# A change to a kernel

A Trainium2 kernel in raw Bass. Each change is traced through the code before it is run; then its result is given, and at the end why.

## The inputs

From the reference program:

~~~python
D_MODEL = 1024
BATCH = 1
SEQ = 1024
DEPTH = 2
CTX_LEN = 256
GRID_W = 64
N_MIXERS = 3
EPS = 1e-6
CONV_WIDTH = 31
HEAD_DIM = 64
N_Q_HEADS = D_MODEL // HEAD_DIM
N_KV_HEADS = N_Q_HEADS // 4
Q_PER_KV = N_Q_HEADS // N_KV_HEADS
WINDOW = 128
ATTN_BLOCK = 128
ROPE_BASE = 10000.0
GMLP_CHUNK = 128
GMLP_WIDTH = 2 * D_MODEL
GMLP_GROUP_DIM = 128
GMLP_GROUPS = GMLP_WIDTH // GMLP_GROUP_DIM
FFN_DIM = 2816
FFN_CONV_WIDTH = 3
kernel_name = "hybrid_interleaved_conv_swa_gmlp_dit"
_drawn_inputs = setup_inputs
def setup_inputs(seed: int = 0) -> dict:
    key = jax.random.key(seed)
    keys = jax.random.split(key, 32)
    ks = [keys[i] for i in range(32)]
    counter = [0]
    def nrm(shape, s):
        k = ks[counter[0]]
        counter[0] += 1
        return jax.random.normal(k, shape, jnp.float32) * s
    D = D_MODEL
    n_a = len(range(0, DEPTH, N_MIXERS))
    n_b = len(range(1, DEPTH, N_MIXERS))
    n_c = len(range(2, DEPTH, N_MIXERS))
    qkv_dim = (N_Q_HEADS + 2 * N_KV_HEADS) * HEAD_DIM
    return {
        "x": nrm((BATCH, SEQ, D), 1.0),
        "c": nrm((BATCH, D), 1.0),
        "ctx": nrm((BATCH, CTX_LEN, D), 1.0),
        "c_ctx": nrm((D,), 1.0),
        "ada_w": nrm((DEPTH, D, 6 * D), 0.5 * D ** -0.5),
        "ada_b": nrm((DEPTH, 6 * D), 0.02),
        "norm_g": 1.0 + nrm((DEPTH, 4, D), 0.02),
        "ffn_w_up": nrm((DEPTH, D, 2 * FFN_DIM), D ** -0.5),
        "ffn_conv_w": nrm((DEPTH, FFN_CONV_WIDTH, 2 * FFN_DIM), FFN_CONV_WIDTH ** -0.5),
        "ffn_conv_b": nrm((DEPTH, 2 * FFN_DIM), 0.02),
        "ffn_w_down": nrm((DEPTH, FFN_DIM, D), FFN_DIM ** -0.5),
        "cm_w_in": nrm((n_a, D, 2 * D), D ** -0.5),
        "cm_b_in": nrm((n_a, 2 * D), 0.02),
        "cm_dw_w": nrm((n_a, CONV_WIDTH, D), CONV_WIDTH ** -0.5),
        "cm_dw_b": nrm((n_a, D), 0.02),
        "cm_ln_g": 1.0 + nrm((n_a, D), 0.02),
        "cm_ln_b": nrm((n_a, D), 0.02),
        "cm_w_out": nrm((n_a, D, D), D ** -0.5),
        "cm_b_out": nrm((n_a, D), 0.02),
        "attn_w_qkv": nrm((n_b, D, qkv_dim), D ** -0.5),
        "attn_sink": nrm((n_b, N_Q_HEADS), 0.5),
        "attn_w_o": nrm((n_b, N_Q_HEADS * HEAD_DIM, D), D ** -0.5),
        "gm_w_in": nrm((n_c, D, 2 * GMLP_WIDTH), D ** -0.5),
        "gm_b_in": nrm((n_c, 2 * GMLP_WIDTH), 0.02),
        "gm_ln_g": 1.0 + nrm((n_c, GMLP_WIDTH), 0.02),
        "gm_ln_b": nrm((n_c, GMLP_WIDTH), 0.02),
        "gm_w_s": nrm((n_c, GMLP_GROUPS, GMLP_CHUNK, GMLP_CHUNK), GMLP_CHUNK ** -0.5),
        "gm_b_s": 1.0 + nrm((n_c, GMLP_GROUPS, GMLP_CHUNK), 0.02),
        "gm_w_out": nrm((n_c, GMLP_WIDTH, D), GMLP_WIDTH ** -0.5),
    }
def setup_inputs(seed=0):
    import zlib
    import numpy as np
    out = dict(_drawn_inputs(seed))
    spreads = {}
    factors = {'norm_g': 3.151,
     'ffn_conv_b': 5.347,
     'cm_b_in': 7.487,
     'cm_dw_b': 4.276,
     'cm_ln_g': 7.075,
     'cm_ln_b': 7.895,
     'cm_b_out': 4.562,
     'attn_sink': 64.0}
    for name, (base, spread) in spreads.items():
        noise = np.random.default_rng([zlib.crc32(name.encode()), seed]).standard_normal(out[name].shape)
        drawn = base * np.exp(spread * noise) if base else spread * noise
        out[name] = __import__('jax').numpy.asarray(drawn.astype(out[name].dtype))
    for name, factor in factors.items():
        out[name] = (out[name] * factor).astype(out[name].dtype)
    return out
~~~

## The kernel

This version passes the check below. Parts that the changes do not touch are left out, as marked.

~~~python
from contextlib import ExitStack
import numpy as np
import concourse.bass as bass
from concourse import mybir
ALU = mybir.AluOpType
ACT = mybir.ActivationFunctionType
F32 = mybir.dt.float32
F32R = mybir.dt.float32r
BF16 = mybir.dt.bfloat16
AX_X = mybir.AxisListType.X
ds = bass.ds
P = 128
D = 1024
KT = D // P
LAT, CTX = 1024, 256
TOK = LAT + CTX
FFN = 2816
FT = FFN // P
CW = 31
PAD = CW // 2
# ... lines 21 to 24 left out
BLK = 128
# ... lines 26 to 29 left out
N_MOD = 48
ADA_FIRST = 8
ADA_A, ADA_B, ADA_GAP, ADA_JOIN = 8, 24, 40, 42
GA, MIX, HALF, MIX1 = 660, 644, 640, 516
GB, MIXB = TOK - GA, TOK - MIX
ZA = PAD + MIX + PAD
ZB0 = MIX - PAD
ZC = LAT - ZB0 + PAD
ZB = ZC + CTX + PAD
# ... lines 39 to 46 left out
    at = 0
# ... lines 48 to 56 left out
def stream_units():
    at, out = 0, {}
# ... lines 59 to 64 left out
def plan():
    glu_a, glu_b = dict(t0=0, n=GA), dict(t0=GA, n=GB)
    mix_a, mix_b = dict(t0=0, n=MIX), dict(t0=MIX, n=MIXB)
    A, B = dict(t0=0, n=HALF), dict(t0=HALF, n=HALF)
    A1, B1, C1 = dict(t0=0, n=512), dict(t0=512, n=512), dict(t0=LAT, n=CTX)
    pre_gb = dict(kind="pre", layer=0, which=0, chunk=glu_b, w=GB, t="T", hosted=True)
    ln_a = dict(kind="ln", chunk=mix_a, hosted=True)
    ln_b = dict(kind="ln", chunk=mix_b, hosted=True, steps=6)
    join_b = dict(kind="join", layer=0, chunk=mix_b, w=HALF, t0=HALF, y="zB", sq=24, sums=21, updates=8, hosted=True)
# ... lines 74 to 80 stand in the diff
          dict(kind="glu", chunk=glu_b, pairs=8, units=[("glu", 0, 8)], ada=ADA_B, host=ln_a), ln_a,
          dict(kind="cm", chunk=mix_a, pairs=4, units=[("cm_out", 0, 4)], y="zA", sq=0, sums=0),
# ... lines 83 to 138 stand in the diff
    for x in ph:
        for name, _, n in x.get("units", []):
            if x["kind"] != "ffn":
# ... lines 142 to 148 left out
def backbone(nc, xT, wstream, adastream, vec, consts, bconsts, rope, out):
    ph, n_pairs, pair_tiles = plan()
    assert len(pair_tiles) == n_pairs
    with ExitStack() as ctx:
        at = [(nc.sbuf_base + 31) // 32 * 32]
# ... lines 154 to 158 left out
        def sb(name, shape, dt, offset):
            return nc.alloc_sbuf_tensor_at(name, shape, dt, offset=offset)
# ... lines 161 to 169 left out
        a_hi = sb("a_hi", [P, KT, GA], F32R, rX)
        a_lo = sb("a_lo", [P, KT, GA], F32R, rX + KT * GA * 4)
        ada_first = sb("ada_first", [P, ADA_FIRST, KT, 2 * P], F32, rX)
        assert 4 * ADA_FIRST * KT * 2 * P <= rAcc - rX
        zA = sb("zA", [P, KT, ZA], F32, rZA)
        zB = sb("zB", [P, KT, ZB], F32, rZB)
# ... lines 176 to 178 left out
        ug, uv, cg, cv = u_both[:, 0], u_both[:, 1], cgv[:, 0], cgv[:, 1]
# ... lines 180 to 182 left out
        T = sb("T", [P, KT, GA], F32, rT)
# ... lines 184 to 193 left out
        rB, rQ, rO, rR = rX + 42240, rX + 110976, rX + 94592, rX + 127360
        o32 = sb("o32", [P, KT, 512], F32, rO)
        rb = [sb(f"rb{j}", [P, 512], F32, rO + 8192 + 2048 * j) for j in range(2)]
# ... lines 197 to 202 stand in the diff
        rope_sb = sb("rope_sb", [P, 2, LAT], F32, rR)
        pT = sb("pT", [P, 5, QPK * BLK], F32, rR)
        wide = {"zA": zA, "zB": zB, "T": T, "y4": sb("y4", [P, KT, 516], F32, rB),
# ... lines 206 to 215 left out
        def wide_ap(name, w):
            if name == "T" and w == GB:
                return t_gb[:]
            return wide[name][:, :, 0:w]
        rms = sb("rms", [P, GA], F32, take(GA * 4))
# ... lines 221 to 223 left out
        mod = [sb(f"mod{l}", [P, 2, 48], F32, take(384)) for l in range(2)]
# ... lines 225 to 228 left out
        ones, ident, rot = (cst[:, i, :] for i in range(3))
        b_ident, mask_left, mask_right = (bcst[:, i, :] for i in range(3))
        PS = ctx.enter_context(nc.psum_tensor("PS", [P, 8, 512], F32))
        def sem(name):
            return ctx.enter_context(nc.semaphore(name))
        loaded = [sem(f"loaded{j}") for j in range(2)]
        hi_ready, lo_ready = sem("hi_ready"), sem("lo_ready")
        unit_done, evacuated = sem("unit_done"), sem("evacuated")
# ... lines 237 to 240 left out
        const_loaded, rope_loaded = sem("const_loaded"), sem("rope_loaded")
        h_loaded = [sem(f"h_loaded{n}") for n in range(2)]
        eps_set, pad_set = sem("eps_set"), sem("pad_set")
        norm_step = sem("norm_step")
        squared, summed, y_scaled, h_updated = sem("squared"), sem("summed"), sem("y_scaled"), sem("h_updated")
        in_normed, in_modulated, in_hi, in_lo = sem("in_normed"), sem("in_modulated"), sem("in_hi"), sem("in_lo")
# ... lines 247 to 250 left out
        zh_done, zl_done, y_added = sem("zh_done"), sem("zl_done"), sem("y_added")
        rot_done, rope_step = sem("rot_done"), sem("rope_step")
        k_hi, k_lo = sem("k_hi"), sem("k_lo")
        v_turned, v_stored = sem("v_turned"), sem("v_stored")
# ... lines 255 to 261 left out
        def above_zero(value):
            return not isinstance(value, int) or value > 0
# ... lines 264 to 284 left out
        def parted(ap2, w):
            return ap2.rearrange("p (a b) -> p a b", a=n_parts(w))
        def slot(j, w):
            a = n_parts(w)
            return PS[:, 2 * j:2 * j + a, 0:w // a]
# ... lines 290 to 301 left out
        def wide_rms(ap, w):
            return ap.unsqueeze(1).to_broadcast([P, KT, w])
        def two_rms(w):
            return rms[:, 0:w].unsqueeze(1).to_broadcast([P, 2, w])
        def conv_out(k):
            return zA[:, k, 0:MIX] if k < KT else zB[:, k - KT, 0:MIXB]
        def ring(x, k):
# ... lines 309 to 314 left out
            return acc[:, k % 2, 0:x.get("w", x["chunk"]["n"])]
        def ring_free(x, k):
            slots = dict(zA=8, zB=2, yA=4, yB=2, y4=8)[x["y"]]
# ... lines 318 to 323 stand in the diff
            if x["y"] == "yA":
                return t_wo[:, 2 * m:2 * m + 2]
            return (cgv if m % 2 == 0 else acc)[:, :, 0:HALF]
# ... lines 327 to 336 left out
        def _(sp):
# ... lines 338 to 385 left out
        def _(act):
            A = nc.scalar.activation
            def split(q, j):
                if isinstance(q, int) and q >= n_pairs:
                    return
                act.wait_ge(loaded[j], 16 * q + 16)
                if above_zero(2 * q + j - 1):
                    act.wait_ge(unit_done, 2 * q + j - 1)
                nt = tiles_of_pair(q)
                A(w_hi[:, j, 0:nt], raw[:, j, 0:nt], ACT.Copy).then_inc(hi_ready, 1)
# ... lines 396 to 400 left out
            def squares(x, src, t):
                if above_zero(x["s"]):
                    act.wait_ge(norm_step, x["s"])
                if above_zero(x["n"]):
                    act.wait_ge(in_lo, 4 * x["n"])
                A(t, src, ACT.Square).then_inc(norm_step, 1)
            def root(s, w, bank=4):
                act.wait_ge(norm_step, s)
                A(two(rms[:, 0:w], w), misc(w, bank), ACT.Sqrt, bias=eps_t[:]).then_inc(norm_step, 1)
            def chunk_of(x):
                return x["chunk"]["t0"], x.get("w", x["chunk"]["n"])
            def pre_squares(x):
                t0, w = chunk_of(x)
# ... lines 414 to 425 stand in the diff
                act.wait_ge(in_normed, 4 * n + m + 1)
                if m == 0:
                    act.wait_ge(mod_ready, 6 if layer else 2 + 2 * which)
                for k in range(2):
                    for o, width, cnd in segments(t0, w):
                        md = mod[layer][:, cnd, 24 * which:24 * which + 24]
                        f = 2 * m + k
                        last = A(tiles[:, k, o:o + width], tiles[:, k, o:o + width], ACT.Identity,
                                 scale=md[:, 8 + f:9 + f], bias=md[:, f:f + 1])
                last.then_inc(in_modulated, 1)
            def high_part(n, m, tiles):
                act.wait_ge(in_modulated, 4 * n + m + 1)
                A(a_hi[:, 2 * m:2 * m + 2, 0:tiles.shape[2]], tiles, ACT.Copy).then_inc(in_hi, 1)
            def pre_tiles(x, m, last_reader):
# ... lines 440 to 442 left out
                if m == 0 and above_zero(2 * last_reader):
                    act.wait_ge(unit_done, 2 * last_reader)
                high_part(x["n"], m, tiles)
            def post_squares(x):
                w = x["chunk"]["n"]
                if "after_ffn" in x:
                    act.wait_ge(y_added, x["d"])
                else:
                    act.wait_ge(evacuated, 2 * x["q"])
                squares(x, wide_ap(x["y"], w), wide_ap(x["t"], w))
            def store(x):
# ... lines 454 to 459 stand in the diff
                A(ring(x, k)[:, 0:x["w"]], h[:, k, x["t0"]:x["t0"] + x["w"]], ACT.Square).then_inc(squared, 1)
            def ln_silu(x, m):
                act.wait_ge(in_normed, 4 * x["n"] + m + 1)
# ... lines 463 to 465 left out
            def y_square(x, k):
                if above_zero(ring_free(x, k)):
                    act.wait_ge(summed, x["sums"] + ring_free(x, k))
                w = x["chunk"]["n"]
                A(ring(x, k)[:, 0:w], wide[x["y"]][:, k, 0:w], ACT.Square).then_inc(squared, 1)
            def cm_units(x):
                q0, w = x["q"], x["chunk"]["n"]
# ... lines 473 to 485 left out
            for x in ph:
# ... lines 487 to 537 left out
                        tiles = t_gb if host["kind"] == "pre" else t_mix
# ... lines 539 to 608 left out
                if kind == "ffn":
# ... lines 610 to 617 left out
                    for gi, (f0, nf) in enumerate(groups):
# ... lines 619 to 698 left out
                        def down(i, q=q, p=p, d=d, gi=gi, nf=nf):
                            q = q + i
                            for j in range(2):
# ... lines 702 to 720 left out
                                else:
# ... lines 722 to 725 left out
                                    dst = parted((ug, uv)[j][:, 0:n_out], n_out)
# ... lines 727 to 739 left out
                        if join and gi == end:
                            act.wait_ge(unit_done, 2 * x["inner"]["q"] + 8)
                            for m in range(4):
                                tiles = join_tiles(join, m)
                                modulate(join["n"], m, tiles, 0, 1, HALF)
                                high_part(join["n"], m, tiles)
# ... lines 746 to 793 stand in the diff
                        if above_zero(4 * (g - 3)):
                            act.wait_ge(scored, 4 * (g - 3))
                        if at_cut == 0:
                            act.wait_ge(norm_step, s)
                            act.wait_ge(rope_step, 3 * x["r"])
                            act.wait_ge(k_lo, x["k"])
                            act.wait_ge(unit_done, 2 * q0)
# ... lines 801 to 833 left out
        def _(dve):
            TT, TS, STT = nc.vector.tensor_tensor, nc.vector.tensor_scalar, nc.vector.scalar_tensor_tensor
            conv_at = [0]
            def split(q, j):
                if isinstance(q, int) and q >= n_pairs:
                    return
                dve.wait_ge(hi_ready, 2 * q + j + 1)
                nt = tiles_of_pair(q)
                TT(w_lo[:, j, 0:nt], raw[:, j, 0:nt], w_hi[:, j, 0:nt].bitcast(F32), ALU.subtract).then_inc(lo_ready, 1)
# ... lines 843 to 871 left out
            def sum_tiles(s, t):
                for i, n in enumerate((4, 2, 1)):
                    dve.wait_ge(norm_step, s + i)
                    TT(t[:, 0:n], t[:, 0:n], t[:, n:2 * n], ALU.add).then_inc(norm_step, 1)
            def invert(s, w):
                dve.wait_ge(norm_step, s)
                nc.vector.reciprocal(rms[:, 0:w], rms[:, 0:w]).then_inc(norm_step, 1)
# ... lines 879 to 900 left out
            def remainder(n, m, tiles):
                w = tiles.shape[2]
                dve.wait_ge(in_hi, 4 * n + m + 1)
                TT(a_lo[:, 2 * m:2 * m + 2, 0:w], tiles, a_hi[:, 2 * m:2 * m + 2, 0:w].bitcast(F32), ALU.subtract).then_inc(in_lo, 1)
            def pre_remainder(x, m):
                remainder(x["n"], m, wide_ap(x["t"], x["w"])[:, 2 * m:2 * m + 2])
            def post_scale(x):
                w = x["chunk"]["n"]
                y = wide_ap(x["y"], w)
                dve.wait_ge(norm_step, x["s"] + 7)
                TT(y, y, wide_rms(rms[:, 0:w], w), ALU.mult).then_inc(norm_step, 1)
            def post_update(x, first, last_k):
                t0, w = x["chunk"]["t0"], x["chunk"]["n"]
                y = wide_ap(x["y"], w)
                dve.wait_ge(norm_step, x["s"] + 8)
                for k in range(first, last_k):
                    for o, n, cnd in segments(t0, w):
                        hk = h[:, k, t0 + o:t0 + o + n]
                        at_gate = 24 * x["which"] + 16 + k
                        last = STT(hk, y[:, k, o:o + n], mod[x["layer"]][:, cnd, at_gate:at_gate + 1], hk, ALU.mult, ALU.add)
                if last_k == KT:
                    last.then_inc(norm_step, 1)
            def sum_square(sums, sq, k, total, tile):
                dve.wait_ge(squared, sq + k + 1)
                if k == 1:
                    TT(total, tile(0), tile(1), ALU.add).then_inc(summed, 1)
                if k > 1:
                    dve.wait_ge(summed, sums + k - 1)
                    TT(total, total, tile(k), ALU.add).then_inc(summed, 1)
            def cm_sum(x, k):
                w = x["chunk"]["n"]
                sum_square(x["sums"], x["sq"], k, rms[:, 0:w], lambda i: ring(x, i)[:, 0:w])
            def h_sum(x, k):
                sum_square(x["sums"] + 7, x["sq"] + 8, k, h_total(x), lambda i: ring(x, i)[:, 0:x["w"]])
            def join_scale(x, k):
                w = x["chunk"]["n"]
                y = wide[x["y"]][:, k, 0:w]
                dve.wait_ge(norm_step, x["s"] + 3)
                TT(y, y, rms[:, 0:w], ALU.mult).then_inc(y_scaled, 1)
# ... lines 940 to 946 stand in the diff
                    last = STT(hk, y[:, o:o + n], mod[x["layer"]][:, cnd, at_gate:at_gate + 1], hk, ALU.mult, ALU.add)
                last.then_inc(h_updated, 1)
            def join_tail(x, q, begun=0):
                for m in range(begun, 5):
                    if m < 4:
                        dve.wait_ge(norm_step, x["s"] + 6)
                        if x["y"] == "zB" and m > 1:
                            dve.wait_ge(in_lo, 4 * x["n"] + m - 1)
                        TT(join_tiles(x, m), h[:, 2 * m:2 * m + 2, x["t0"]:x["t0"] + x["w"]], two_rms(x["w"]),
                           ALU.mult).then_inc(in_normed, 1)
                    if m:
# ... lines 958 to 963 stand in the diff
                y = wide[x["y"]]
                TT(y[:], y[:], wide_rms(rms[:, 0:w], w), ALU.mult).then_inc(norm_step, 1)
            def narrow_update(x, first, last_k):
                t0, w = x["chunk"]["t0"], x["chunk"]["n"]
                dve.wait_ge(norm_step, x["s"] + 4)
                for k in range(first, last_k):
                    hk = h[:, k, t0:t0 + w]
# ... lines 971 to 1039 left out
            for x in ph:
# ... lines 1041 to 1166 left out
                if kind == "ffn":
# ... lines 1168 to 1177 left out
                    for gi, (f0, nf) in enumerate(groups):
# ... lines 1179 to 1310 left out
                        q += 4
                        if gi:
                            d += KT
# ... lines 1314 to 1359 stand in the diff
                        dve.wait_ge(qs_cut, at_cut + 1)
                        cb, kv = g % 16 // 4 * BLK, g % 4
                        sh = part // 2 * 64
                        dh = sh if part % 2 == 0 else 64 - sh
                        heads = slice(4 * kv + part // 2, 4 * kv + 4, 2)
                        STT(qs_lo[dh:dh + 64, heads, :], qh[g // 16][sh:sh + 64, 2 * kv:2 * kv + 2, cb:cb + BLK], HD ** -0.5,
                            qs_hi[sh:sh + 64, heads, :].bitcast(F32), ALU.mult, ALU.subtract).then_inc(qs_ready, 1)
# ... lines 1367 to 1407 left out
        def _(pe):
# ... lines 1409 to 1430 left out
            def average(s, t0_ap, w, bank=4):
                pe.wait_ge(norm_step, s)
                ones_product(t0_ap, w, bank, True, True).then_inc(norm_step, 1)
            def average_summed(sums, total, w, bank=4):
                pe.wait_ge(summed, sums)
                ones_product(total, w, bank, True, True).then_inc(norm_step, 1)
# ... lines 1437 to 1457 left out
            for x in ph:
# ... lines 1459 to 1538 left out
                if kind == "ffn":
# ... lines 1540 to 1546 left out
                    for gi, (f0, nf) in enumerate(groups):
# ... lines 1548 to 1572 left out
                        def down(i, q=q, p=p, nf=nf, n=ch["n"], gi=gi):
                            for j in range(2):
                                if first_of(i) and j == 0:
                                    pe.wait_ge(zl_done, p - 1)
                                mid = {}
# ... lines 1578 to 1580 left out
                                    mid[4] = sums_of_squares
                                if join and gi == end and 2 * i + j == 6:
                                    mid[1] = sums_of_h
                                unit(q + i, j, z_hi, z_lo, n, nf, mid)
# ... lines 1585 to 1611 stand in the diff
                        kv, head = g % 4, 4 * (g % 4) + hh
                        tiles, masks = attn_keys(g // 4)
                        wt = len(tiles)
                        pe.wait_ge(qs_ready, 4 * g + 4)
                        pe.wait_ge(k_lo, x["k"])
# ... lines 1617 to 1620 left out
                        for c0, c1, src in pieces:
# ... lines 1622 to 1624 left out
                            keys = ks[:, kv, src:src + m]
# ... lines 1626 to 1682 left out
    rope = np.stack([np.cos(ang), np.sin(ang)], axis=1).astype(np.float32)
# ... lines 1684 to 1696 left out
        units = []
# ... lines 1698 to 1703 left out
    units = tiles_of(x["cm_w_in"][0], [f for i in range(8) for f in (i, 8 + i)])
# ... lines 1705 to 1724 left out
    consts, masks, rope = shape_constants()
# ... lines 1726 to 1735 left out
~~~

## The check

Each version is built for the chip and then run in the instruction-level simulator with its race detector on. The run must end, and the outputs must be finite and agree with the reference within bounds. A version can fail by a data race, a semaphore race, a deadlock, NaN or inf, wrong values, a read of memory that it has not written, or a refusal by the build. The simulator fills memory that was never written with NaN and refuses most reads of bytes that still belong to an earlier tile.

## Change 1, to the kernel above

~~~diff
--- before.py
+++ after.py
@@ -74,7 +74,9 @@
     cm_b = dict(kind="cm", chunk=mix_b, y="zB", sq=24, sums=21, hosted=True)
     post_a = dict(kind="post", layer=0, which=1, chunk=A, y="zA", t="zB", hosted=True, after_ffn=True)
     pre_a1 = dict(kind="pre", layer=1, which=0, chunk=A1, w=512, t="zA", hosted=True)
-    post_b = dict(kind="post", layer=0, which=1, chunk=B, y="zB", t="zA", hosted=True, after_ffn=True)
+    post_b0 = dict(kind="post0", chunk=B, y="zB", sq=40, sums=35, updates=16, hosted=True)
+    pre_b1 = dict(kind="pre1", chunk=B1, sq=48, sums=42, hosted=True)
+    pre_c1 = dict(kind="pre1", chunk=C1, sq=56, sums=49, hosted=True)
     n0, n1 = sum(ffn_pairs(0)), sum(ffn_pairs(1))
     ph = [dict(kind="pre", layer=0, which=0, chunk=glu_a, w=GA, t="T", first=True),
           dict(kind="glu", chunk=glu_a, pairs=8, units=[("glu", 0, 8)], ada=ADA_A, host=pre_gb), pre_gb,
@@ -83,56 +85,56 @@
           dict(kind="join", layer=0, chunk=mix_a, w=MIX, t0=0, y="zA", sq=0, sums=0, updates=0),
           dict(kind="ffn", layer=0, chunk=A, w=MIX, pairs=n0 + 4, y="zA", inner=cm_b, ln=ln_b, join=join_b, begun=True,
                units=[("ffn0", 0, n0 - 4), ("cm_out", 0, 4), ("ffn0", n0 - 4, 4)]), ln_b, join_b, post_a,
-          dict(kind="ffn", layer=0, chunk=B, w=HALF, pairs=n0, y="zB", units=[("ffn0", 0, n0)], head=post_a, tail=pre_a1, begun=True),
-          pre_a1, post_b,
-          dict(kind="qkv", chunk=A1, pairs=6, order=[2, 3, 4, 5, 0, 1], head=post_b)]
-    for c, n in ((C1, 2), (B1, 6)):
-        ph += [dict(kind="pre", layer=1, which=0, chunk=c, w=c["n"], t="o32"),
-               dict(kind="qkv", chunk=c, pairs=n, order=list(range(n)))]
+          dict(kind="ffn", layer=0, chunk=B, w=HALF, pairs=n0, y="zB", units=[("ffn0", 0, n0)], head=post_a, tail=pre_a1, last=post_b0,
+               begun=True),
+          pre_a1, post_b0, pre_b1, pre_c1,
+          dict(kind="qkv", pairs=14, parts=[(A1, [2, 3, 4, 5, 0, 1]), (B1, [0, 1, 2, 3, 4, 5]), (C1, [0, 1])],
+               post=post_b0, pres=[pre_a1, pre_b1, pre_c1])]
     mix_a1, mix_b1 = dict(t0=0, n=MIX1), dict(t0=MIX1, n=LAT - MIX1)
-    post_b = dict(kind="post", layer=1, which=0, chunk=mix_b1, y="yB", sq=56, sums=49, narrow=True, hosted=True, steps=5)
+    post_b = dict(kind="post", layer=1, which=0, chunk=mix_b1, y="yB", sq=80, sums=70, narrow=True, hosted=True, steps=5)
     ph += [dict(kind="attn"),
            dict(kind="wo", layer=1, units=[("w_o", 0, 4), ("w_o", 0, 4)], pairs=8, chunk=mix_a1, y="yA", w=MIX1, t0=0,
-                sq=40, sums=35, updates=16)]
+                sq=64, sums=56, updates=32, scaled=16)]
     pre_b = dict(kind="pre", layer=1, which=1, chunk=B1, w=512, t="t4", hosted=True)
     post_a = dict(kind="post", layer=1, which=1, chunk=A1, y="y4", t="t4", store=True, hosted=True, after_ffn=True)
-    last = dict(kind="last", layer=1, which=1, chunk=B1, y="y4", sq=64, sums=56, updates=24)
+    last = dict(kind="last", layer=1, which=1, chunk=B1, y="y4", sq=88, sums=77, updates=40, scaled=24)
     ph += [post_b, dict(kind="ffn", layer=1, chunk=A1, w=516, pairs=n1, y="y4", units=[("ffn1", 0, n1)], head=post_b, tail=pre_b,
                         begun=True), pre_b, post_a,
            dict(kind="ffn", layer=1, chunk=B1, w=512, pairs=n1, y="y4", units=[("ffn1", 0, n1)], head=post_a, last=last), last]
-    steps = dict(pre=7, post=9, ln=13, join=6, wo=6, last=3)
+    steps = dict(pre=7, post=9, ln=13, join=6, wo=6, last=3, post0=6, pre1=3)
     at = dict(q=0, s=0, n=0, p=0, d=0, g=0, r=0, k=0, v=0)
     released = [None, None]
     for x in ph:
         x.update(at)
         at["q"] += x.get("pairs", 0)
         at["s"] += x.get("steps", steps.get(x["kind"], 0))
-        at["n"] += x["kind"] in ("pre", "ln", "join", "wo")
+        at["n"] += x["kind"] in ("pre", "ln", "join", "wo", "pre1")
         if x["kind"] == "ffn":
             at["p"] += FT
             at["d"] += KT * (len(GROUPS[x["layer"]]) - 1)
         if x["kind"] == "glu":
             at["g"] += 8
         if x["kind"] == "qkv":
-            x["units"] = [("qkv", o, 1) for o in x["order"]]
+            x["units"] = [("qkv", o, 1) for _, order in x["parts"] for o in order]
             x["list"] = []
-            for n in range(2 * x["pairs"]):
-                at_unit = 2 * x["order"][n // 2] + n % 2
-                kind = "kvqqqq"[at_unit // 2]
-                latent = x["chunk"]["t0"] < LAT
-                u = dict(kind=kind, tile=at_unit % 2 if at_unit < 4 else at_unit - 4, roped=latent and kind != "v",
-                         r=at["r"], k=at["k"], v=at["v"], free=released[n % 2])
-                if u["roped"]:
-                    at["r"] += 1
-                    released[n % 2] = ("rope", 3 * at["r"])
-                if kind == "k":
-                    at["k"] += 1
-                    if not u["roped"]:
-                        released[n % 2] = ("k_lo", at["k"])
-                if kind == "v":
-                    at["v"] += 1
-                    released[n % 2] = ("v_turned", at["v"])
-                x["list"].append(u)
+            for part, (chunk, order) in enumerate(x["parts"]):
+                for n in range(2 * len(order)):
+                    at_unit = 2 * order[n // 2] + n % 2
+                    kind = "kvqqqq"[at_unit // 2]
+                    u = dict(kind=kind, tile=at_unit % 2 if at_unit < 4 else at_unit - 4, roped=chunk["t0"] < LAT and kind != "v",
+                             r=at["r"], k=at["k"], v=at["v"], free=released[n % 2], t0=chunk["t0"], w=chunk["n"],
+                             fresh=x["pres"][part]["n"] if n == 0 else None)
+                    if u["roped"]:
+                        at["r"] += 1
+                        released[n % 2] = ("rope", 3 * at["r"])
+                    if kind == "k":
+                        at["k"] += 1
+                        if not u["roped"]:
+                            released[n % 2] = ("k_lo", at["k"])
+                    if kind == "v":
+                        at["v"] += 1
+                        released[n % 2] = ("v_turned", at["v"])
+                    x["list"].append(u)
         if "inner" in x:
             x["inner"].update(q=x["q"] + n0 - 4, n=x["n"] + 1)
     tiles = []
@@ -197,6 +199,7 @@
         tb = [sb(f"tb{j}", [P, 512], F32, rO + 12288 + 2048 * j) for j in range(2)]
         qh = [sb("qA", [P, KT, 512], F32, rQ), sb("qB", [P, KT, 512], F32, rB)]
         o_out = [o32, qh[0]]
+        o_low = sb("o_low", [P, KT, CTX], F32, rO)
         ks = sb("ks", [P, NKV, TOK], F32R, rB + 16384)
         v_sb = sb("v_sb", [P, TOK // BLK, NKV * HD], F32, rB + 16384 + 20480)
         assert rB + 16384 + 20480 + 10240 <= rO
@@ -318,6 +321,12 @@
             return max(1, k - slots) if k >= slots else 0
         def h_total(x):
             return t_wo[:, 7] if x["y"] == "yA" else cg[:, 0:HALF]
+        def pre1_tiles(x, m):
+            return (qh[1] if x["chunk"]["t0"] < LAT else o_low)[:, 2 * m:2 * m + 2]
+        def pre1_ring(x, k):
+            return qh[1][:, k] if x["chunk"]["t0"] < LAT else qh[1][:, 4 + k // 2, k % 2 * CTX:(k % 2 + 1) * CTX]
+        def pre1_total(x):
+            return ug[:, 0:x["chunk"]["n"]]
         def join_tiles(x, m):
             if x["y"] == "zA":
                 return t_mix[:, 2 * m:2 * m + 2]
@@ -414,12 +423,6 @@
                 t, hs = wide_ap(x["t"], w), h[:, :, t0:t0 + w]
                 if x["layer"] == 0 and x["which"] == 0:
                     act.wait_ge(h_loaded[t0 > 0], 16)
-                if x["t"] == "o32" and x["r"]:
-                    act.wait_ge(rope_step, 3 * x["r"])
-                if above_zero(x["k"]):
-                    act.wait_ge(k_lo, x["k"])
-                if above_zero(x["v"]):
-                    act.wait_ge(v_stored, x["v"])
                 squares(x, hs, t)
             def modulate(n, m, tiles, layer, which, t0):
                 w = tiles.shape[2]
@@ -454,6 +457,10 @@
                 t0, w = chunk_of(x)
                 act.wait_ge(norm_step, x["s"] + 9)
                 act.dma_start(out[:, :, t0:t0 + w], h[:, :, t0:t0 + w]).then_inc(stored, 16)
+            def pre1_square(x, k, updates):
+                t0, w = x["chunk"]["t0"], x["chunk"]["n"]
+                act.wait_ge(h_updated, updates + k + 1)
+                A(pre1_ring(x, k), h[:, k, t0:t0 + w], ACT.Square).then_inc(squared, 1)
             def h_square(x, k):
                 act.wait_ge(h_updated, x["updates"] + k + 1)
                 act.wait_ge(summed, x["sums"] + 7 + ring_free(x, k))
@@ -746,48 +753,69 @@
                                 if m == 1:
                                     split(q, 1)
                 if kind == "qkv":
-                    w, t0 = ch["n"], ch["t0"]
-                    head = x.get("head")
-                    if head:
-                        act.wait_ge(y_added, x["d"])
-                        act.dma_start(rope_sb[:], rope).then_inc(rope_loaded, 16)
-                    for i in range(x["pairs"]):
-                        q = q0 + i
-                        for j in range(2):
-                            u = x["list"][2 * i + j]
+                    post, (pre_a1, pre_b1, pre_c1) = x["post"], x["pres"]
+                    def key_or_value_out(u, at_unit):
+                        j, t0, w, g = at_unit % 2, u["t0"], u["w"], 2 * u["tile"]
+                        if u["kind"] == "k":
+                            if u["roped"]:
+                                act.wait_ge(rope_step, 3 * u["r"] + 3)
+                            else:
+                                act.wait_ge(evacuated, 2 * q0 + at_unit + 1)
+                            src = tb[j] if u["roped"] else rb[j]
+                            A(ks[0:64, g, t0:t0 + w], src[0:64, 0:w], ACT.Copy)
+                            A(ks[64:128, g + 1, t0:t0 + w], src[64:128, 0:w], ACT.Copy)
+                            A(ks[0:64, g + 1, t0:t0 + w], src[64:128, 0:w], ACT.Copy).then_inc(k_hi, 1)
+                        if u["kind"] == "v":
+                            act.wait_ge(v_turned, u["v"] + 1)
+                            A(v_sb[:, t0 // BLK:(t0 + w) // BLK, u["tile"] * P:(u["tile"] + 1) * P],
+                              PS[:, 6 + j, 0:w].rearrange("p (a b) -> p a b", b=P), ACT.Copy).then_inc(v_stored, 1)
+                    for t in range(30):
+                        q, j = q0 + t // 2, t % 2
+                        if t < 28 and t not in (12, 24):
                             split(q + j, 1 - j)
-                            if head and i == 0 and j == 0:
-                                post_squares(head)
-                            if head and i == 1 and j == 0:
-                                root(head["s"] + 5, head["chunk"]["n"], 6)
-                            if head and i == 4 and j == 0:
-                                act.wait_ge(norm_step, s)
-                            if u["free"] and u["free"][0] == "rope":
-                                act.wait_ge(rope_step, u["free"][1])
-                            if u["free"] and u["free"][0] == "k_lo":
-                                act.wait_ge(k_lo, u["free"][1])
-                            if u["free"] and u["free"][0] == "v_turned":
-                                act.wait_ge(v_turned, u["free"][1])
-                            if i == 0 and j == 0 and not head:
-                                act.wait_ge(norm_step, s)
-                            act.wait_ge(unit_done, 2 * q + j + 1)
-                            A(parted(rb[j][:, 0:w], w), slot(j, w), ACT.Copy).then_inc(evacuated, 1)
-                        for j in range(2):
-                            u = x["list"][2 * i + j]
-                            g = 2 * u["tile"]
-                            if u["kind"] == "k":
-                                if u["roped"]:
-                                    act.wait_ge(rope_step, 3 * u["r"] + 3)
-                                else:
-                                    act.wait_ge(evacuated, 2 * q + j + 1)
-                                src = tb[j] if u["roped"] else rb[j]
-                                A(ks[0:64, g, t0:t0 + w], src[0:64, 0:w], ACT.Copy)
-                                A(ks[64:128, g + 1, t0:t0 + w], src[64:128, 0:w], ACT.Copy)
-                                A(ks[0:64, g + 1, t0:t0 + w], src[64:128, 0:w], ACT.Copy).then_inc(k_hi, 1)
-                            if u["kind"] == "v":
-                                act.wait_ge(v_turned, u["v"] + 1)
-                                A(v_sb[:, t0 // BLK:(t0 + w) // BLK, u["tile"] * P:(u["tile"] + 1) * P],
-                                  PS[:, 6 + j, 0:w].rearrange("p (a b) -> p a b", b=P), ACT.Copy).then_inc(v_stored, 1)
+                        if t == 0:
+                            act.wait_ge(y_added, x["d"])
+                            act.dma_start(rope_sb[:], rope).then_inc(rope_loaded, 16)
+                            y_square(post, 7)
+                            root(post["s"] + 1, HALF, 6)
+                        if t in (3, 4, 5):
+                            for k in range((0, 2, 6)[t - 3], (2, 6, KT)[t - 3]):
+                                pre1_square(pre_b1, k, post["updates"])
+                        if t == 7:
+                            root(pre_b1["s"] + 1, 512, 6)
+                        if t in (9, 10):
+                            for m in range(2 * (t - 9), 2 * (t - 8)):
+                                modulate(pre_b1["n"], m, pre1_tiles(pre_b1, m), 1, 0, 512)
+                        if t in (14, 15):
+                            act.wait_ge(in_lo, 4 * pre_b1["n"] + 4)
+                            for k in range(4 * (t - 14), 4 * (t - 13)):
+                                pre1_square(pre_c1, k, post["updates"] + 8)
+                        if t == 18:
+                            root(pre_c1["s"] + 1, CTX, 6)
+                        if t in (21, 22):
+                            for m in range(2 * (t - 21), 2 * (t - 20)):
+                                modulate(pre_c1["n"], m, pre1_tiles(pre_c1, m), 1, 0, LAT)
+                        if t >= 2:
+                            key_or_value_out(x["list"][t - 2], t - 2)
+                        if t >= 28:
+                            continue
+                        u = x["list"][t]
+                        if u["free"] and u["free"][0] == "rope":
+                            act.wait_ge(rope_step, u["free"][1])
+                        if u["free"] and u["free"][0] == "k_lo":
+                            act.wait_ge(k_lo, u["free"][1])
+                        if u["free"] and u["free"][0] == "v_turned":
+                            act.wait_ge(v_turned, u["free"][1])
+                        act.wait_ge(unit_done, 2 * q0 + t + 1)
+                        nxt = {11: pre_b1, 23: pre_c1}.get(t)
+                        if nxt:
+                            high_part(nxt["n"], 0, pre1_tiles(nxt, 0))
+                        A(rb[j][:, 0:u["w"]], slot(j, u["w"])[:, 0], ACT.Copy).then_inc(evacuated, 1)
+                        if nxt:
+                            high_part(nxt["n"], 1, pre1_tiles(nxt, 1))
+                            split(q + 1, 1)
+                            for m in (2, 3):
+                                high_part(nxt["n"], m, pre1_tiles(nxt, m))
                 if kind == "attn":
                     def cut(at_cut):
                         g, part = at_cut // 4, at_cut % 4
@@ -940,7 +968,7 @@
             def join_update(x, k):
                 t0, w = x["chunk"]["t0"], x["chunk"]["n"]
                 y = wide[x["y"]][:, k, 0:w]
-                dve.wait_ge(y_scaled, x["updates"] + k + 1)
+                dve.wait_ge(y_scaled, x.get("scaled", x["updates"]) + k + 1)
                 for o, n, cnd in segments(t0, w):
                     hk = h[:, k, t0 + o:t0 + o + n]
                     at_gate = 24 * x.get("which", 0) + 16 + k
@@ -958,6 +986,30 @@
                         remainder(x["n"], m - 1, join_tiles(x, m - 1))
                     if m == 2:
                         split(q, 1)
+            def post0_scale(x, first, last_k):
+                y = wide[x["y"]]
+                dve.wait_ge(norm_step, x["s"] + 3)
+                TT(y[:, first:last_k, 0:LAT - HALF], y[:, first:last_k, 0:LAT - HALF],
+                   rms[:, 0:LAT - HALF].unsqueeze(1).to_broadcast([P, last_k - first, LAT - HALF]), ALU.mult).then_inc(norm_step, 1)
+            def post0_scale_context(x):
+                TT(o_low[:], wide[x["y"]][:, :, LAT - HALF:HALF], wide_rms(rms[:, LAT - HALF:HALF], CTX), ALU.mult).then_inc(norm_step, 1)
+            def post0_update(x, first, last_k):
+                for k in range(first, last_k):
+                    dve.wait_ge(norm_step, x["s"] + 4 + k // 4)
+                    hk = h[:, k, HALF:LAT]
+                    STT(hk, wide[x["y"]][:, k, 0:LAT - HALF], mod[0][:, 0, 40 + k:41 + k], hk, ALU.mult, ALU.add).then_inc(h_updated, 1)
+            def post0_update_context(x, first, last_k):
+                dve.wait_ge(norm_step, x["s"] + 6)
+                for k in range(first, last_k):
+                    hk = h[:, k, LAT:TOK]
+                    STT(hk, o_low[:, k], mod[0][:, 1, 40 + k:41 + k], hk, ALU.mult, ALU.add).then_inc(h_updated, 1)
+            def pre1_sum(x, first, last_k):
+                for k in range(first, last_k):
+                    sum_square(x["sums"], x["sq"], k, pre1_total(x), lambda i: pre1_ring(x, i))
+            def pre1_normed(x, m):
+                t0, w = x["chunk"]["t0"], x["chunk"]["n"]
+                dve.wait_ge(norm_step, x["s"] + 3)
+                TT(pre1_tiles(x, m), h[:, 2 * m:2 * m + 2, t0:t0 + w], two_rms(w), ALU.mult).then_inc(in_normed, 1)
             def narrow_scale(x):
                 w = x["chunk"]["n"]
                 dve.wait_ge(norm_step, x["s"] + 3)
@@ -1314,46 +1366,90 @@
                         if join and gi == end:
                             join_tail(join, q)
                 if kind == "qkv":
-                    w, t0 = ch["n"], ch["t0"]
-                    head = x.get("head")
-                    if head:
-                        dve.wait_ge(rope_loaded, 16)
-                    for i in range(x["pairs"]):
-                        q = q0 + i
-                        for j in range(2):
+                    post, (pre_a1, pre_b1, pre_c1) = x["post"], x["pres"]
+                    def rope_first(at_unit):
+                        u, j = x["list"][at_unit], at_unit % 2
+                        if not u["roped"]:
+                            return
+                        t0, w = u["t0"], u["w"]
+                        keys = u["k"] - (at_unit > 0 and x["list"][at_unit - 1]["kind"] == "k")
+                        dve.wait_ge(evacuated, 2 * q0 + at_unit + 1)
+                        if above_zero(keys):
+                            dve.wait_ge(k_hi, keys)
+                            dve.wait_ge(k_lo, keys)
+                        if above_zero(3 * u["r"]):
+                            dve.wait_ge(rope_step, 3 * u["r"])
+                        TT(tb[j][:, 0:w], rb[j][:, 0:w], rope_sb[:, 0, t0:t0 + w], ALU.mult).then_inc(rope_step, 1)
+                    def rope_last(at_unit):
+                        u, j = x["list"][at_unit], at_unit % 2
+                        if not u["roped"]:
+                            return
+                        t0, w, r3 = u["t0"], u["w"], 3 * u["r"]
+                        dve.wait_ge(rot_done, u["r"] + 1)
+                        dve.wait_ge(rope_step, r3 + 1)
+                        TT(rb[j][:, 0:w], PS[:, 4 + j, 0:w], rope_sb[:, 1, t0:t0 + w], ALU.mult).then_inc(rope_step, 1)
+                        dve.wait_ge(rope_step, r3 + 2)
+                        dst = tb[j][:, 0:w] if u["kind"] == "k" else qh[t0 // 512][:, u["tile"], 0:w]
+                        TT(dst, tb[j][:, 0:w], rb[j][:, 0:w], ALU.add).then_inc(rope_step, 1)
+                    def key_low(at_unit):
+                        u, j = x["list"][at_unit], at_unit % 2
+                        if u["kind"] != "k":
+                            return
+                        t0, w, g = u["t0"], u["w"], 2 * u["tile"]
+                        dve.wait_ge(k_hi, u["k"] + 1)
+                        src = tb[j] if u["roped"] else rb[j]
+                        TT(ks[64:128, g, t0:t0 + w], src[0:64, 0:w], ks[0:64, g, t0:t0 + w].bitcast(F32), ALU.subtract)
+                        TT(ks[64:128, g + 1, t0:t0 + w], src[64:128, 0:w], ks[64:128, g + 1, t0:t0 + w].bitcast(F32),
+                           ALU.subtract).then_inc(k_lo, 1)
+                    cm_sum(post, 6)
+                    cm_sum(post, 7)
+                    dve.wait_ge(rope_loaded, 16)
+                    for t in range(30):
+                        q, j = q0 + t // 2, t % 2
+                        nxt = {12: pre_b1, 24: pre_c1}.get(t)
+                        if nxt:
+                            for m in range(4):
+                                remainder(nxt["n"], m, pre1_tiles(nxt, m))
+                                if m == 1:
+                                    split(q, 1)
+                        if t >= 2:
+                            rope_last(t - 2)
+                        if 1 <= t <= 28:
+                            rope_first(t - 1)
+                        if t < 28 and not nxt:
                             split(q + j, 1 - j)
-                        for j in range(2):
-                            u = x["list"][2 * i + j]
-                            g = 2 * u["tile"]
-                            r3 = 3 * u["r"]
-                            if u["roped"]:
-                                dve.wait_ge(evacuated, 2 * q + j + 1)
-                                if above_zero(u["k"]):
-                                    dve.wait_ge(k_hi, u["k"])
-                                    dve.wait_ge(k_lo, u["k"])
-                                if above_zero(r3):
-                                    dve.wait_ge(rope_step, r3)
-                                TT(tb[j][:, 0:w], rb[j][:, 0:w], rope_sb[:, 0, t0:t0 + w], ALU.mult).then_inc(rope_step, 1)
-                                dve.wait_ge(rot_done, u["r"] + 1)
-                                dve.wait_ge(rope_step, r3 + 1)
-                                TT(rb[j][:, 0:w], PS[:, 4 + j, 0:w], rope_sb[:, 1, t0:t0 + w], ALU.mult).then_inc(rope_step, 1)
-                                dve.wait_ge(rope_step, r3 + 2)
-                                dst = tb[j][:, 0:w] if u["kind"] == "k" else qh[t0 // 512][:, u["tile"], 0:w]
-                                TT(dst, tb[j][:, 0:w], rb[j][:, 0:w], ALU.add).then_inc(rope_step, 1)
-                            if u["kind"] == "k":
-                                dve.wait_ge(k_hi, u["k"] + 1)
-                                src = tb[j] if u["roped"] else rb[j]
-                                TT(ks[64:128, g, t0:t0 + w], src[0:64, 0:w], ks[0:64, g, t0:t0 + w].bitcast(F32), ALU.subtract)
-                                TT(ks[64:128, g + 1, t0:t0 + w], src[64:128, 0:w], ks[64:128, g + 1, t0:t0 + w].bitcast(F32),
-                                   ALU.subtract).then_inc(k_lo, 1)
-                        if head and i == 0:
-                            sum_tiles(head["s"] + 1, wide_ap(head["t"], head["chunk"]["n"]))
-                        if head and i == 1:
-                            invert(head["s"] + 6, head["chunk"]["n"])
-                        if head and i == 2:
-                            post_scale(head)
-                        if head and i == 3:
-                            post_update(head, 0, KT)
+                        if t == 1:
+                            invert(post["s"] + 2, HALF)
+                            post0_scale(post, 0, 4)
+                        if t == 2:
+                            post0_scale(post, 4, 8)
+                            post0_update(post, 0, 2)
+                        if t == 3:
+                            post0_update(post, 2, 6)
+                        if t == 4:
+                            post0_update(post, 6, 8)
+                            pre1_sum(pre_b1, 1, 3)
+                        if t == 5:
+                            pre1_sum(pre_b1, 3, 6)
+                        if t == 6:
+                            pre1_sum(pre_b1, 6, 8)
+                            post0_scale_context(post)
+                        if t == 7:
+                            invert(pre_b1["s"] + 2, 512)
+                        if t in (8, 9):
+                            for m in range(2 * (t - 8), 2 * (t - 7)):
+                                pre1_normed(pre_b1, m)
+                        if t in (13, 14):
+                            post0_update_context(post, 4 * (t - 13), 4 * (t - 12))
+                        if t in (15, 16):
+                            pre1_sum(pre_c1, 1 if t == 15 else 4, 4 if t == 15 else 8)
+                        if t == 19:
+                            invert(pre_c1["s"] + 2, CTX)
+                        if t == 20:
+                            for m in range(4):
+                                pre1_normed(pre_c1, m)
+                        if t >= 2:
+                            key_low(t - 2)
                 if kind == "attn":
                     def cut(at_cut):
                         g, part = at_cut // 4, at_cut % 4
@@ -1585,27 +1681,36 @@
                         repeat_or_unroll(pe, 4, down, ln)
                         q += 4
                 if kind == "qkv":
-                    w, t0 = ch["n"], ch["t0"]
-                    head = x.get("head")
-                    for i in range(x["pairs"]):
-                        q = q0 + i
-                        if head and i == 1:
-                            average(head["s"] + 4, wide_ap(head["t"], head["chunk"]["n"])[:, 0], head["chunk"]["n"], 6)
-                        for j in range(2):
-                            unit(q, j, a_hi, a_lo, w, KT, fresh=None if i or j else x["n"] - 1)
-                        for j in range(2):
-                            u = x["list"][2 * i + j]
-                            pe.wait_ge(evacuated, 2 * q + j + 1)
-                            if u["roped"]:
-                                if above_zero(3 * (u["r"] - 1)):
-                                    pe.wait_ge(rope_step, 3 * (u["r"] - 1))
-                                MM(PS[:, 4 + j, 0:w], rot, rb[j][:, 0:w], start=True, stop=True).then_inc(rot_done, 1)
-                            if u["kind"] == "v":
-                                if above_zero(u["v"] - 1):
-                                    pe.wait_ge(v_stored, u["v"] - 1)
-                                for b in range(w // BLK):
-                                    last = nc.tensor.transpose(PS[:, 6 + j, b * BLK:(b + 1) * BLK], rb[j][:, b * BLK:(b + 1) * BLK], ident)
-                                last.then_inc(v_turned, 1)
+                    post, (pre_a1, pre_b1, pre_c1) = x["post"], x["pres"]
+                    def post_average():
+                        average_summed(post["sums"] + 7, rms[:, 0:HALF], HALF, 6)
+                    def b1_average():
+                        average_summed(pre_b1["sums"] + 7, pre1_total(pre_b1), 512, 6)
+                    def c1_average():
+                        pe.wait_ge(v_stored, 4)
+                        average_summed(pre_c1["sums"] + 7, pre1_total(pre_c1), CTX, 6)
+                    def turned_or_rotated(at_unit):
+                        u, j = x["list"][at_unit], at_unit % 2
+                        w = u["w"]
+                        pe.wait_ge(evacuated, 2 * q0 + at_unit + 1)
+                        if u["roped"]:
+                            if above_zero(3 * (u["r"] - 1)):
+                                pe.wait_ge(rope_step, 3 * (u["r"] - 1))
+                            MM(PS[:, 4 + j, 0:w], rot, rb[j][:, 0:w], start=True, stop=True).then_inc(rot_done, 1)
+                        if u["kind"] == "v":
+                            pe.wait_ge(norm_step, (pre_c1 if u["t0"] == LAT else pre_b1)["s"] + 2)
+                            if above_zero(u["v"] - 1):
+                                pe.wait_ge(v_stored, u["v"] - 1)
+                            for b in range(w // BLK):
+                                last = nc.tensor.transpose(PS[:, 6 + j, b * BLK:(b + 1) * BLK], rb[j][:, b * BLK:(b + 1) * BLK], ident)
+                            last.then_inc(v_turned, 1)
+                    for t in range(29):
+                        if t < 28:
+                            u = x["list"][t]
+                            mid = {0: {5: post_average}, 7: {3: b1_average}, 18: {3: c1_average}}.get(t, {})
+                            unit(q0 + t // 2, t % 2, a_hi, a_lo, u["w"], KT, mid, u["fresh"])
+                        if t:
+                            turned_or_rotated(t - 1)
                 if kind == "attn":
                     def scores(n):
                         g, hh = n // QPK, n % QPK
~~~

### Trace

1. Hunks in order.
- Plan: `post_b` of layer 0 becomes `post_b0`, with `pre_b1` and `pre_c1` new. One `qkv` phase of 14 pairs replaces three. `sq`, `sums` and `updates` are renumbered, `scaled` is new, and `n` also counts "pre1".
- Buffers: `o_low` is 8 KiB at `rO`. The helpers `pre1_tiles`, `pre1_ring` (in `qB`) and `pre1_total` (in `ug`) are added.
- ACT: three waits leave `pre_squares`. `pre1_square` is added and the qkv loop becomes a 30-trip pipeline.
- DVE: `join_update` takes `scaled`. The `post0_*` and `pre1_*` helpers and a new loop are added.
- PE: three averages sit in banks 6/7 inside units 0, 7 and 18, and rotation or transpose trails by one unit.

2. Counters. `join_b` uses squares 24..40 and sums 21..35. `post_b0` takes 40..48 and 35..42, `pre_b1` 48..56 and 42..49, `pre_c1` 56..64 and 49..56. `wo` then starts at 64/56 and ends at 80/70, `post_b` takes 80/70, and `last` 88/77. `h_updated` has 16 from the joins, 16 from `post_b0` (8 latent, 8 context) and 8 from `wo`, so `last` starts at 40. `y_scaled` gets nothing from `post_b0`, so 16 and 24 are right.

3. Weight order. The units go A1, B1, C1, where C1 stood before B1. The list `x["units"]` and `x["list"]` come from the same `parts`, so tile and unit match. Pairs are 6+6+2 = 14.

4. Step numbers of `post_b0` (base s): average s+1, root s+2, invert s+3, two scales s+4 and s+5, context scale s+6. `post0_update` waits for `x["s"] + 4 + k // 4`, which is the scale that wrote that half. `pre_b1` has base s+6 and needs 3 steps; `pre_c1` follows with 3.

5. Can `b1_average` overtake the context scale? In trip 6 DVE runs `pre1_sum(pre_b1, 6, 8)` and then `post0_scale_context(post)`. PE waits only for `summed`, so its increment may come before DVE's. The next wait is `root(pre_b1["s"] + 1, 512, 6)`, at s+7, which needs all seven increments whichever lands first. So the overwrite of `rms` follows the context scale's read. The wait for s+6 in `post0_update_context` stands in trip 13, after DVE has passed s+8 and s+9. No wait is satisfied early, though a stricter count of increments would make this the weakest semaphore spot.

6. PSUM banks 6/7. `post_average` is 640 wide and fills 6 and 7. The later `b1_average` depends on `summed`, hence on `h_updated`, hence on the root having read them. Transposes wait for `pre_b1["s"] + 2`, the root's read. `c1_average` waits for `v_stored` 4, all four A1 and B1 values copied out, and the C1 transposes wait for `pre_c1["s"] + 2`. All bank uses are ordered. Unit outputs use banks 0 and 2 (`slot(j, w)[:, 0]`, w at most 512) and rotations use 4 and 5.

7. Splits. Trip t splits unit t+1: t=0 gives (q0,1), t=1 gives (q0+1,0). Trips 12 and 24 are skipped. ACT does that split in trip 11 as `split(q + 1, 1)` = (q0+6,1), and DVE in trip 12 as `split(q, 1)`, the same pair. Trip 27 prepares the next phase's first tile, as before.

8. First trips. DVE `cm_sum(post, 7)` needs ACT's `y_square(post, 7)` at t=0. That needs sum 5, which comes before `cm_sum(post, 6)`. PE averages in unit 0, ACT takes the root, DVE inverts at t=1. DVE's `rope_last(0)` at t=2 needs a rotation that PE issues after unit 1, whose tile was split at t=0. ACT's squares at t=3, 4, 5 need updates from DVE trips 2, 3, 4, and DVE's sums at 4, 5, 6 come after those updates. No cycle.

9. Middle. ACT root t=7 needs PE unit 7, which needs DVE trip 6 and the split of trip 6. Normed at 8, 9; modulated at 9, 10. At t=11 ACT waits for `unit_done` 2*q0+12, so unit 11 has finished reading `a_hi`; `remainder` follows `in_hi`, so `a_lo` is free too. PE unit 12 uses `fresh`; its preceding `turned_or_rotated(10)` needs only evacuation 11.

10. `rb`/`tb` reuse. Evacuation of unit t waits on unit t-2's release. `rope_first(12)` has k=2 after a value unit, so it waits for keys 2, met by `key_low(9)` in trip 11. `rope_first(13)` has k=3 after a key, so it waits for 2, and `tb[1]` was last used by key 1. `rope_first(9)` waits for none, as `tb[1]` held only a query. Unit 26 waits for `k_lo` 5; `key_low(24)` in trip 26 needs `k_hi`, issued by ACT earlier in trip 26. That closes.

11. `qB` reuse. B1 squares fill tiles 0..7; `pre1_normed` overwrites them after the summed chain and `norm_step`. C1 squares at tiles 4..7 wait for `in_lo` 4n+4, the last read of B1 tiles. B1 query tile 4 is written in trip 22, and the C1 sums end in trip 16. `o_low` holds the scaled context until trip 14 and is rewritten at 20; it ends at `rO + 8192`, where `rb` begins.

12. C1 chain: updates at DVE 13, 14; squares at ACT 14, 15; sums at 15, 16; PE unit 18; root 18; invert 19; normed 20; modulate 21, 22; high part after unit 23. `v_stored` 4 comes in ACT trip 17, from a transpose after unit 16. Last trips: values 26 and 27 leave at t=28, 29 and PE's loop reaches `turned_or_rotated(27)`.

13. Overlap with `zB`. Its context columns live until trip 6, while `qB` is written from trip 3 and `ug` from trip 4. The offsets of `zA`, `zB` and `ug` are left out, so this stays unproved. `ks` writes start at ACT trip 10, after s+7, when `zB` is dead. `a_hi` and `a_lo` end at `rX + 42240`, exactly where `qB` begins.

14. The squares 0..6 and sums 1..5 of `post_b0` lie in ffn lines left out (the `last=` path), as does their order against the `rms` reads of the tail `pre_a1`. The printed lines show no fault. The removed waits in `pre_squares` guarded `o32`, which no pre phase uses now.

15. Operands: one PSUM input at most per DVE instruction, SBUF float32 inputs elsewhere, and the average widths fit a bank (320, 256, 128). The riskiest printed access is the overwrite of `rms` by the B1 root, closed by its wait for s+7. With counts, banks and reuse closing, the forecast is a pass, with the doubt on the hidden ffn tail and the hidden offsets.

Verdict before the run: it passes the check (chance of passing: 68 in 100).

### Result

The version passed the check. It also gave the right result on a Trainium2 chip.

## Why change 1 passed

A near version deadlocked:

~~~text
DeadlockException: Deadlock detected!
simulate(): machine quiescent with 17 timeline(s) still parked — deadlock:
  core 0 I-10138: parked on SemWait { wait: SyncWait { sync_type: semaphore, id: 126, ant_name: Some("y_scaled"), wait_mode: sem_ge_imm, wait_value: Some(33), wait_reg: None }, receive_overhead_ns: 7 }
  core 0 I-24208: parked on SemWait { wait: SyncWait { sync_type: semaphore, id: 103, ant_name: Some("lo_ready"), wait_mode: sem_ge_imm, wait_value: Some(240), wait_reg: None }, receive_overhead_ns: 12 }
[cut]
~~~

From that version to this one:

~~~diff
--- before.py
+++ after.py
@@ -95,8 +95,8 @@
     ph += [dict(kind="attn"),
            dict(kind="wo", layer=1, units=[("w_o", 0, 4), ("w_o", 0, 4)], pairs=8, chunk=mix_a1, y="yA", w=MIX1, t0=0,
-                sq=64, sums=56, updates=32)]
+                sq=64, sums=56, updates=32, scaled=16)]
     pre_b = dict(kind="pre", layer=1, which=1, chunk=B1, w=512, t="t4", hosted=True)
     post_a = dict(kind="post", layer=1, which=1, chunk=A1, y="y4", t="t4", store=True, hosted=True, after_ffn=True)
-    last = dict(kind="last", layer=1, which=1, chunk=B1, y="y4", sq=88, sums=77, updates=40)
+    last = dict(kind="last", layer=1, which=1, chunk=B1, y="y4", sq=88, sums=77, updates=40, scaled=24)
     ph += [post_b, dict(kind="ffn", layer=1, chunk=A1, w=516, pairs=n1, y="y4", units=[("ffn1", 0, n1)], head=post_b, tail=pre_b,
                         begun=True), pre_b, post_a,
@@ -969,5 +969,5 @@
                 t0, w = x["chunk"]["t0"], x["chunk"]["n"]
                 y = wide[x["y"]][:, k, 0:w]
-                dve.wait_ge(y_scaled, x["updates"] + k + 1)
+                dve.wait_ge(y_scaled, x.get("scaled", x["updates"]) + k + 1)
                 for o, n, cnd in segments(t0, w):
                     hk = h[:, k, t0 + o:t0 + o + n]
~~~

The easiest place to break was the count behind `join_update`, which waits on `y_scaled` but signals `h_updated`. Before this change both counts rose together, 8 per join, so `x["updates"]` served for both. `post_b0` adds 16 to `h_updated` (8 in `post0_update`, 8 in `post0_update_context`) and nothing to `y_scaled`, because its scales increment `norm_step`.

At `wo` the two stand at 32 and 16. The near version waited with `x["updates"] + k + 1`, which is 33 for k = 0. `y_scaled` can reach only 24 even after all eight `wo` scales. That is the message's parked wait, `y_scaled` with `wait_value: Some(33)`. The wait on `lo_ready` for 240 is likely the tensor queue starved of a split that the stopped vector queue never issued; the message does not name the link.

Here `scaled=16` makes the first wait 17, and `scaled=24` makes `last` wait from 25, while its `h_updated` count starts at 40. The rule comes from the code and the message: the threshold must count that semaphore's own increments. The `rms` overwrite by the B1 root is held by its wait for all seven steps.

The trace in hindsight. The forecast was right. Step 2 decided it: "`y_scaled` gets nothing from `post_b0`, so 16 and 24 are right". Recounted, the two joins give 16 and `wo` brings 24, while `h_updated` goes 16, 32, 40. The seven increments of step 5, the splits of step 7, the key counts of step 10 and the value count of step 12 also hold on recount. One clause proves false: step 9 says `turned_or_rotated(10)` "needs only evacuation 11", but unit 10 is a value, so it also waits for `pre_b1["s"] + 2`, as step 6 itself says; the root that meets this wait stands in ACT trip 7, so no cycle follows. Steps 13 and 14 rested on left-out offsets and ffn lines, and the start of step 8 on hidden sums; the clean run with the race detector settles them for the simulator, and the chip gave the right result. Step 15 named the `rms` overwrite as riskiest, whereas the near version's fault lay in the `scaled` count.

To carry over. When a change adds increments to one of two semaphores that a helper addressed with a single base, recount each semaphore separately at every later user, and check that each wait's threshold can be reached by that semaphore's own increments.
